# A change to a kernel

A Trainium2 kernel in raw Bass. Each change is traced through the code before it is run; then its result is given, and at the end why.

## The inputs

From the reference program:

~~~python
D_MODEL = 1024
BATCH = 1
SEQ = 512
DEPTH = 2
DEC_BATCH = 8
DEC_SEQ = 4
PAST_LEN = 4096
PAGE_SIZE = 128
D_MIX = D_MODEL
GROUP_WIDTH = D_MIX // 4
HEAD_DIM = 64
CONV_WIDTH = 4
EPS = 1e-6
SSD_WIDTH = GROUP_WIDTH
SSD_HEADS = SSD_WIDTH // HEAD_DIM
SSD_STATE = 64
SSD_GROUPS = 2
SSD_CONV_DIM = SSD_WIDTH + 2 * SSD_GROUPS * SSD_STATE
SSD_CHUNK = 64
RET_WIDTH = GROUP_WIDTH
RET_HEADS = RET_WIDTH // HEAD_DIM
RET_CHUNK = 64
ROPE_BASE = 10000.0
GLA_WIDTH = GROUP_WIDTH
GLA_HEADS = 4
GLA_KEY_WIDTH = GLA_WIDTH // 2
GLA_DK = GLA_KEY_WIDTH // GLA_HEADS
GLA_DV = GLA_WIDTH // GLA_HEADS
GLA_GATE_RANK = 16
GLA_GATE_TEMP = 16.0
GLA_CHUNK = 16
LRU_WIDTH = GROUP_WIDTH
LRU_BLOCKS = LRU_WIDTH // HEAD_DIM
LRU_BLOCK_DIM = HEAD_DIM
LRU_C = 8.0
D_FF = -(-8 * D_MODEL // (3 * 256)) * 256
IN_DIM = sum(IN_WIDTHS)
kernel_name = 'hybrid_parallel_heads_decode_step'
~~~

The reference program's inputs, by name, type and shape:

~~~text
x_prompt: float32 [1, 512, 1024]
x_sample: float32 [8, 4, 1024]
state_ssd_conv: float32 [2, 8, 3, 512]
state_ssd: float32 [2, 8, 4, 64, 64]
state_ret: float32 [2, 8, 4, 64, 64]
state_gla: float32 [2, 8, 4, 32, 64]
state_lru_conv: float32 [2, 8, 3, 256]
state_lru: float32 [2, 8, 256]
norm_mix: float32 [2, 1024]
w_in: float32 [2, 1024, 3092]
ssd_conv_w: float32 [2, 4, 512]
ssd_conv_b: float32 [2, 512]
ssd_dt_bias: float32 [2, 4]
ssd_a_log: float32 [2, 4]
ssd_d: float32 [2, 4]
ssd_norm: float32 [2, 256]
ret_norm: float32 [2, 256]
gla_w_gate2: float32 [2, 16, 128]
gla_b_gate: float32 [2, 128]
gla_norm: float32 [2, 256]
lru_conv_w: float32 [2, 4, 256]
lru_conv_b: float32 [2, 256]
lru_w_a: float32 [2, 4, 64, 64]
lru_b_a: float32 [2, 256]
lru_w_x: float32 [2, 4, 64, 64]
lru_b_x: float32 [2, 256]
lru_lambda: float32 [2, 256]
w_out: float32 [2, 1024, 1024]
norm_ffn: float32 [2, 1024]
w_gate: float32 [2, 1024, 2816]
w_up: float32 [2, 1024, 2816]
w_down: float32 [2, 2816, 1024]
norm_final: float32 [1024]
~~~

## The kernel

This version passes the check below. Parts that the changes do not touch are left out, as marked.

~~~python
from contextlib import ExitStack
import numpy as np
import concourse.bass as bass
from concourse import mybir
ALU = mybir.AluOpType
ACT = mybir.ActivationFunctionType
F32 = mybir.dt.float32
F32R = mybir.dt.float32r
P = 128
DM = 1024
KT = DM // P
DEPTH = 2
SEQ = 512
NSEQ = 8
SLEN = 4
# ... lines 16 to 21 stand in the diff
FT = DFF // P
CH = [(c, c * P, P) for c in range(SEQ // P)] + [(4, SEQ, NS)]
SAMPLE = 4
GDK = 32
CLAMP = 40.0 * 16.0
STREAM = 3 + SEQ + NSEQ * (3 + SLEN)
CW = STREAM - 3
IN_UNITS = [("misc", None), ("xbc", 256), ("xbc", 384), ("xbc", 512), ("xbc", 640), ("lx", 2836), ("lx", 2964),
# ... lines 30 to 33 left out
NIN = len(IN_UNITS)
OUT0 = NIN
FFN0 = OUT0 + KT
GROUP = KT
# ... lines 38 to 45 left out
def down_unit(g, m):
    return GROUP0[g] + 2 * GROUPS[g][1] + m
PLAIN = {u: u for u in range(FFN0)}
PLAIN |= {down_unit(g, m): FFN0 + KT * g + m for g in range(len(GROUPS)) for m in range(KT)}
DOWN_C = [2 * PLAIN[down_unit(g, 1)] + 1 for g in range(len(GROUPS))]
DOWN_A = [2 * PLAIN[down_unit(g, 2)] for g in range(len(GROUPS))]
# ... lines 52 to 59 left out
    for g, (first, n) in enumerate(GROUPS):
# ... lines 61 to 72 left out
STEPS = [(layer, *name) for layer in range(DEPTH) for name in ORDER]
# ... lines 74 to 82 left out
def low_by(j):
    layer, kind, i = STEPS[j]
    if kind == "unit":
        if (layer, i) in ((0, 0), (0, 1)):
# ... lines 87 to 97 left out
OUT_K = [0, 1, 6, 7, 4, 5, 2, 3]
# ... lines 99 to 101 left out
    at, out = 0, {}
# ... lines 103 to 162 left out
    def __init__(self, sem, per_layer, start=0):
        self.sem, self.per_layer, self.start = sem, per_layer, start
    def at(self, layer, n):
        return layer * self.per_layer + (self.start + n)
def trunk(nc, weights, params, consts, x, s_ssd, s_ret, s_gla, y, o_conv, o_ssd, o_ret, o_gla, o_lru,
          n_ssd, n_ret, n_gla):
    with ExitStack() as ctx:
        def sb(name, cols, dt=F32, parts=P):
            return ctx.enter_context(nc.sbuf_tensor(name, [parts, *cols], dt))
        def sem(name):
            return ctx.enter_context(nc.semaphore(name))
# ... lines 174 to 191 stand in the diff
        rstd = sb("rstd", [20])
# ... lines 193 to 207 stand in the diff
        D = sb("D", [4, P])
        st_stacks = sb("st_stacks", [4, P])
        qt = sb("qt", [2, 2, P])
        E = sb("E", [2, P])
        ge = sb("ge", [3, P])
        V, K, Vd = sb("V", [256]), sb("K", [256]), sb("Vd", [256])
        S0 = sb("S0", [1024])
        S1 = Vx[:, 0:1024]
        sq = Vx[:, 1024:1024 + 2 * TOK].rearrange("p (t n) -> p t n", t=2)
        st_vx, st_wide = Vx[:, 1024:1536], Vx[:, 1536:2048]
        st_k, st_q, st_kl, st_a = (st_stacks[:, i, :] for i in range(4))
        st_p, st_v, st_d, st_o = PT[:, 0, 0:NS], V[:, 0:64], V[:, 64:64 + NS], V[:, P:P + 64]
        gqkc = sb("gqkc", [3, TOK])
# ... lines 221 to 226 stand in the diff
        conv_out = sb("conv_out", [6, 27])
        lru_last = sb("lru_last", [2, 1 + NSEQ])
        early = ExitStack()
        xbc = early.enter_context(nc.sbuf_tensor("xbc", [P, 4, TOK], F32))
        early.close()
        gh, gl = [None] * 4, [None] * 4
        gh[G_RET], gl[G_RET] = sb("gh_ret", [2, TOK], F32R), sb("gl_ret", [2, TOK], F32R)
        early = ExitStack()
        cbuf = early.enter_context(nc.sbuf_tensor("cbuf", [P, 3, STREAM], F32))
        ct = early.enter_context(nc.sbuf_tensor("ct", [P, 2, STREAM], F32))
# ... lines 237 to 242 stand in the diff
            gh[i], gl[i] = sb("gh_" + n, [2, TOK], F32R), sb("gl_" + n, [2, TOK], F32R)
        bank = [ctx.enter_context(nc.psum_tensor(f"bank{i}", [P, 512], F32)) for i in range(8)]
        dense, M = bank[0:3], bank[3:8]
        bank_a, bank_b, bank_c = M[0:2], M[2:4], M[4]
        first, second = slice(0, HALF), slice(HALF, TOK)
        def cst(name, parts=P, lo=0, n=None):
            at, w = CONST[name]
            return cs[0:parts, at + lo:at + (w if n is None else lo + n)]
        def exact(name, parts=P, lo=0, n=None):
            at, w = EXACT[name]
            return cx[0:parts, at + lo:at + (w if n is None else lo + n)]
        def par(layer, name, i=0, n=1):
            at, _ = PARAM[name]
            return pr[:, layer, at + i:at + i + n]
# ... lines 257 to 272 left out
        stored = sem("stored")
        STORES = 8 * 16
        h_new = signal("h_new", 2 * KT)
        h_squared = signal("h_squared", 2 * KT, KT)
        xl_done = signal("xl_done", KT, KT)
        x_part, x_summed, x_sum_hi, x_ready = (
            signal(n, w) for n, w in (("x_part", KT), ("x_summed", KT), ("x_sum_hi", KT), ("x_ready", 2 * KT)))
# ... lines 280 to 285 left out
        p1_taken, u2_taken, u3_taken, a_taken, b_read, b_taken, c_taken = (
            signal(n, FT) for n in ("p1_taken", "u2_taken", "u3_taken", "a_taken", "b_read", "b_taken", "c_taken"))
# ... lines 288 to 308 left out
        ret_a, ret_bin, ret_b, ret_s = (signal(n, 5) for n in ("ret_a", "ret_bin", "ret_b", "ret_s"))
# ... lines 310 to 321 left out
        x_rounded, exact_done = sem("x_rounded"), sem("exact_done")
        y_final, y_stored = sem("y_final"), sem("y_stored")
        def operand(k):
            return gh[k // 2][:, k % 2, :], gl[k // 2][:, k % 2, :]
        def samples(row, first, n=SLEN):
            return row[:, 3 + SEQ:STREAM].rearrange("p (b l) -> p b l", b=NSEQ)[:, :, first:first + n]
        def dense_bank(layer, q):
            return (M[BORROWED[q]] if q in BORROWED else dense[(layer * (2 * NPLAIN) + q) % 3])[:, 0:HALF]
        def norm_banks(i):
            return (dense[2], dense[0], dense[1]) if i == 0 else (M[4], M[0], M[1])
        def step(layer, kind, i):
            return layer * NSTEP + STEP[kind, i]
        def raw_cols(n, lo=0, width=KT * P):
            return raw[:, RAW_SLOT[n] * KT * P + lo:RAW_SLOT[n] * KT * P + lo + width]
        def place(j):
            return slice(BLOCK0[j] % RING * BLOCK, (BLOCK0[j] % RING + WIDE[j]) * BLOCK)
        def sum_cols(kind):
            return wsum[:, SUM_PLACE[kind] * BLOCK:(SUM_PLACE[kind] + 1) * BLOCK]
        def weight_cols(j):
            layer, kind, i = STEPS[j]
            if kind == "unit":
                return layer * NUNIT + i, 0, KT * P
# ... lines 344 to 349 stand in the diff
        @block.sync
        def _(sp):
            def load(n):
                sp.dma_start(raw_cols(n), weights[n]).then_inc(raw_loaded[RAW_SLOT[n]], 16)
# ... lines 354 to 364 left out
            for n in range(4, ALL):
# ... lines 366 to 373 left out
                else:
                    p = next(p for p in range(FT) if u - gate_unit(p) in (0, 1))
                    sp.wait_ge(hi_done, step(layer, "P3" if u > gate_unit(p) else "P2", p) + 1)
# ... lines 377 to 386 left out
            sp.wait_ge(stored, DEPTH * STORES)
        @block.gpsimd
        def _(pool):
            for j in range(2, len(STEPS)):
                layer, kind, i = STEPS[j]
                if LOW_BY[j] == FROM_HBM:
                    n, lo, width = weight_cols(j)
# ... lines 394 to 396 left out
                elif LOW_BY[j] == ON_POOL:
                    whole = raw_cols(layer * NUNIT + i) if kind == "unit" else sum_cols(kind)
                    pool.wait_ge(hi_done, j + 1)
                    nc.gpsimd.tensor_tensor(wl[:, place(j)], whole, wh[:, place(j)].bitcast(F32),
                                            ALU.subtract).then_inc(lo_pool, 1)
        @block.scalar
        def _(act):
            a = nc.scalar.activation
            def hi_first(j):
                act.wait_ge(raw_loaded[j], 16)
                a(wh[:, place(j)], raw_cols(j), ACT.Copy).then_inc(hi_done, 1)
            def hi_block(j, negated_before=False):
                layer, kind, i = STEPS[j]
                if kind in SUM_PLACE:
                    act.wait_ge(sum_made.sem, sum_made.at(layer, 3 * i + SUM_MADE[kind]))
                    whole = sum_cols(kind)
                else:
                    n, lo, width = weight_cols(j)
                    act.wait_ge(raw_loaded[RAW_SLOT[n]], RAW_LOADS[n])
                    whole = raw_cols(n, lo, width)
                if LOW_BY[j] == FROM_HBM and not negated_before:
                    a(wl[:, place(j)], whole, ACT.Copy, scale=-1.0).then_inc(negated, 1)
                a(wh[:, place(j)], whole, ACT.Copy).then_inc(hi_done, 1)
            def negate_after(j, ahead):
                act.wait_ge(product_done, PRODUCTS[j])
                n, lo, width = weight_cols(ahead)
                act.wait_ge(raw_loaded[RAW_SLOT[n]], RAW_LOADS[n])
                a(wl[:, place(ahead)], raw_cols(n, lo, width), ACT.Copy, scale=-1.0).then_inc(negated, 1)
            def hi_after(j, negated_before=False):
                layer, kind, i = STEPS[j]
                if kind == "unit":
# ... lines 428 to 432 left out
            def next_operand(layer, i, m, gain):
                act.wait_ge(h_new.sem, h_new.at(layer, i * KT + m + 1))
                if m >= 3:
                    act.wait_ge(sq_added.sem, sq_added.at(layer, i * (KT - 2) + m - 2))
                square = a(sq[:, m % 2, :] if m else sq_sum[:], h[:, m, :], ACT.Square)
# ... lines 438 to 444 stand in the diff
                if k:
# ... lines 446 to 461 stand in the diff
                act.wait_ge(mean_done.sem, mean_done.at(layer, i + 1))
                a(rstd[:, 0:5], rstd[:, 0:5], ACT.Sqrt).then_inc(root_done.sem, 1)
            act.dma_start(tz[:, 0, 0:KT], consts[:, NCONST:NCONST + KT]).then_inc(gain_loaded, 16)
            hi_first(0)
# ... lines 466 to 472 stand in the diff
                    act.wait_ge(sq_added.sem, m - 2)
                a(sq[:, m % 2, :] if m else sq_sum[:], h[:, m, :], ACT.Square).then_inc(h_squared.sem, 1)
            hi_first(2)
# ... lines 476 to 480 left out
            for layer in range(DEPTH):
                if layer == 0:
                    act.dma_start(pg[:], params[layer][:, GATES_AT:]).then_inc(gates_loaded.sem, 16)
                def dt(_=None):
                    act.wait_ge(params_loaded, 16 * DEPTH)
                    a(ssd_rate[:], par(layer, "a_log", 0, 5), ACT.Exp)
# ... lines 487 to 489 left out
                    a(sp_e[:], sp_a[:], ACT.Exp, scale=-1.0).then_inc(sp_exp.sem, 1)
                def silu_conv(t):
                    act.wait_ge(conv_done.sem, conv_done.at(layer, t + 1))
                    a(xbc[:, t, 0:SEQ], ct[:, t % 2, 0:SEQ], ACT.Silu)
                    a(by_sequence(xbc[:, t, SEQ:TOK]), samples(ct[:, t % 2, :], 0), ACT.Silu).then_inc(conv_silu.sem, 1)
                def ssd_a_(c):
                    act.wait_ge(ssd_a.sem, ssd_a.at(layer, c + 1))
                    if c == SAMPLE:
                        a(st_e[:, 0:2 * NSEQ + 1], M[1][:, 0:2 * NSEQ + 1], ACT.Exp)
                        a(st_e[:, 2 * NSEQ + 1:], M[1][:, 2 * NSEQ + 1:2 * NSEQ + 2], ACT.Exp,
                          scale=-1.0).then_inc(ssd_e.sem, 1)
# ... lines 501 to 504 left out
                    a(K[:, 0:P], M[1][:, 384:512], ACT.Copy).then_inc(ssd_k.sem, 1)
                def gla_copies(c):
                    act.wait_ge(gla_a.sem, gla_a.at(layer, c + 1))
                    a(V[:], M[1][:, 0:256], ACT.Copy)
                    a(K[:, 0:P], M[1][:, 256:384], ACT.Copy).then_inc(gla_kv.sem, 1)
# ... lines 510 to 514 left out
                def ret_a_(c):
                    if c < SAMPLE:
                        act.wait_ge(ret_a.sem, ret_a.at(layer, c + 1))
                        a(V[:], M[3][:, 256:512], ACT.Copy).then_inc(ret_v.sem, 1)
                def lru_gates(_=None):
# ... lines 520 to 530 left out
                    for t in range(2):
                        a(lru_u[t][:, 0:CW], lru_m[t][:, 0:CW], ACT.Tanh, scale=lru_pos[:, t:t + 1]).then_inc(lru_sig.sem, 1)
# ... lines 533 to 535 left out
                def gla_gate(_=None):
# ... lines 537 to 544 left out
                    a(tz[:, 1, :], tz[:, 1, :], ACT.Ln, bias=1.0).then_inc(gla_ge.sem, 1)
                def gla_pre_(c):
# ... lines 547 to 555 left out
                    a(ge[:, 0:2, 0:n], ge[:, 0:2, 0:n], ACT.Exp, scale=s).then_inc(gla_exp.sem, 1)
# ... lines 557 to 571 left out
                def high(i, g, t, src):
                    act.wait_ge(y_out.sem, y_out.at(layer, i + 1))
                    a(gh[g][:, t, :], src, ACT.Copy).then_inc(y_hi.sem, 1)
# ... lines 575 to 584 left out
                def ret_squares(_=None):
                    act.wait_ge(cent_mm.sem, cent_mm.at(layer, 1))
                    a(sq[:, 1, 0:SEQ], M[1][:], ACT.Square).then_inc(cent_second.sem, 1)
# ... lines 588 to 590 left out
                    a(sq[:, :, SEQ:TOK], rv[:, :, SEQ:TOK], ACT.Square).then_inc(n_sq.sem, 1)
                def rotate_send(i):
                    act.wait_ge(rot_in.sem, rot_in.at(layer, 2 * i + 2))
                    for q in range(4):
                        to, of = slice(32 * q, 32 * q + 32), slice(32 * (q ^ 1), 32 * (q ^ 1) + 32)
                        act.dma_start((tz if i else rv)[to], (rq if i else rk)[of]).then_inc(rot_sent.sem, 16)
# ... lines 597 to 606 left out
                for s in range(2 * NIN):
# ... lines 608 to 621 left out
                    for name, *args in SLOTS.get(s, []):
                        if name in stages:
                            stages[name](*args)
                        if (name, *args) == ("ssd_b", SAMPLE):
                            act.wait_ge(ssd_s.sem, ssd_s.at(layer, 5))
                            act.dma_start(o_ssd[layer], S_ssd[:]).then_inc(stored, 16)
                            act.dma_start(n_ssd[layer], S1).then_inc(stored, 16)
                            act.dma_start(o_conv[layer], conv_out[:]).then_inc(stored, 16)
                            act.dma_start(S0[:, 0:512], s_gla[layer]).then_inc(s0_loaded.sem, 16)
                        if (name, *args) == ("ret_b", 2):
                            act.wait_ge(lru_free.sem, lru_free.at(layer, 2))
                            act.dma_start(o_lru[layer], lru_last[:]).then_inc(stored, 16)
                        if (name, *args) == ("gla_b", SAMPLE):
                            act.wait_ge(gla_s.sem, gla_s.at(layer, 5))
                            act.dma_start(o_gla[layer], S_gla[:]).then_inc(stored, 16)
                            act.dma_start(n_gla[layer], S1[:, 0:512]).then_inc(stored, 16)
                            act.dma_start(S0[:], s_ret[layer]).then_inc(s0_loaded.sem, 16)
                        if (name, *args) == ("ret_b", SAMPLE):
                            act.wait_ge(ret_s.sem, ret_s.at(layer, 5))
                            act.dma_start(o_ret[layer], S_ret[:]).then_inc(stored, 16)
                            act.dma_start(n_ret[layer], S1).then_inc(stored, 16)
# ... lines 643 to 645 left out
                def take_p1(p):
                    act.wait_ge(product_done, PRODUCTS[step(layer, "P1", p)])
                    act.wait_ge(c_taken.sem, c_taken.at(layer, p))
                    a(p1[:], bank_a[p % 2][:, 0:HALF], ACT.Copy).then_inc(p1_taken.sem, 1)
                def take_u2(p):
# ... lines 651 to 653 left out
                    a(u2[:, p % 2, :], bank_a[p % 2][:, 0:HALF], ACT.Copy).then_inc(u2_taken.sem, 1)
                def take_u3(p):
                    act.wait_ge(product_done, PRODUCTS[step(layer, "P7", p)])
                    act.wait_ge(b_read.sem, b_read.at(layer, p))
                    a(u3[:], bank_a[p % 2][:, 0:HALF], ACT.Copy).then_inc(u3_taken.sem, 1)
                def silu(p):
                    act.wait_ge(gate_out.sem, gate_out.at(layer, p + 1))
                    a(tz[:, p % 2, :], tz[:, p % 2, :], ACT.Silu).then_inc(gate_silu.sem, 1)
                def act_high(p):
                    act.wait_ge(act_out.sem, act_out.at(layer, p + 1))
                    a(operand(p % GROUP)[0], up[:], ACT.Copy).then_inc(act_hi.sem, 1)
                for m in range(KT):
                    next_part(layer, m)
                    if m == KT - 1:
                        take_p1(0)
                    if m % 2:
                        sums_hi(layer, m // 2)
                    hi_after(step(layer, "unit", OUT0 + m))
                root(layer, 0)
                for g, (p0, n) in enumerate(GROUPS):
                    for p in range(p0, p0 + n):
# ... lines 675 to 678 left out
                        if p == 0:
                            a(zero[:], zero[:], ACT.Silu)
                            negate_after(step(layer, "P2", 0), step(layer, "P3", 0))
                        hi_after(step(layer, "P1", p))
                        hi_after(step(layer, "P2", p), p == 0)
# ... lines 684 to 705 left out
                    for m in range(KT):
                        hi_after(step(layer, "unit", down_unit(g, m)))
                        if p == FT - 1:
                            next_operand(layer, 1, m, lambda m: par(layer, "norm_next", m))
                root(layer, 1)
                act.wait_ge(stored, (layer + 1) * STORES)
        @block.vector
        def _(dve):
            v = nc.vector
            tt, ts, stt, copy = v.tensor_tensor, v.tensor_scalar, v.scalar_tensor_tensor, v.tensor_copy
# ... lines 716 to 723 left out
            def rms_copies(layer, i):
                _, prompt, sample = norm_banks(i)
                dve.wait_ge(rs_spread.sem, rs_spread.at(layer, i + 1))
                copy(rs_bcast[:, 0:SEQ], prompt[:])
                copy(rs_bcast[:, SEQ:TOK], sample[:, 0:NS])
# ... lines 729 to 734 left out
                if 0 < m < KT - 1:
                    dve.drain()
                    tt(sq_sum[:], sq_sum[:], sq[:, m % 2, :], ALU.add).then_inc(sq_added.sem, 1)
            def xl_tile(layer, i, m, gain):
# ... lines 739 to 745 stand in the diff
            v.memset(rstd[:], 1.0)
            v.memset(log_a[:], 0.0)
            v.memset(ones[:], 1.0)
            v.memset(zero[:], 0.0)
            dve.drain()
            dve.wait_ge(hi_done, 1)
# ... lines 752 to 758 stand in the diff
            for m in range(1, KT - 1):
                dve.wait_ge(h_squared.sem, m + 1)
                add_squares(m)
            dve.wait_ge(exact_loaded, 16)
            copy(cx[:], S1[:, 0:NEXACT]).then_inc(exact_done, 1)
            rms_rstd(0, -1)
            for layer in range(DEPTH):
                def take(u, half):
                    q = 2 * PLAIN[u] + half
                    dve.wait_ge(dense_done, layer * (2 * NPLAIN) + (q + 1))
                    return dense_bank(layer, q), slice(half * HALF, (half + 1) * HALF)
                def conv(t, half):
                    u, slot = 1 + t, t % 3
                    acc, cols = take(u, half)
                    row = cbuf[:, slot, :]
                    if half == 0:
                        if t == 0:
                            dve.wait_ge(params_loaded, 16 * DEPTH)
                        v.memset(row[:, 0:3], 0.0)
                        copy(samples(row, 0, 3), par(layer, "history", t * 24, 24).rearrange("p (b l) -> p b l", b=NSEQ))
                        tt(row[:, 3:3 + HALF], acc, rs_bcast[:, cols], ALU.mult).then_inc(dense_free.sem, 1)
                        return
                    n = SEQ - HALF
                    tt(row[:, 3 + HALF:3 + SEQ], acc[:, 0:n], rs_bcast[:, HALF:SEQ], ALU.mult)
                    tt(samples(row, 3), by_sequence(acc[:, n:HALF]), by_sequence(rs_bcast[:, SEQ:TOK]),
                       ALU.mult).then_inc(dense_free.sem, 1)
                    dve.drain()
                    copy(conv_out[:, t, 0:3], row[:, SEQ:SEQ + 3])
                    copy(conv_out[:, t, 3:27].rearrange("p (b l) -> p b l", b=NSEQ), samples(row, 4, 3))
                    if t < 4:
                        taps(t)
                def taps(t):
                    row = cbuf[:, t % 3, :]
                    w, b = ("ssd_conv_w", par(layer, "ssd_conv_b", t)) if t < 4 else ("lru_conv_w", par(layer, "lru_conv_b", t - 4))
# ... lines 793 to 795 left out
                    ts(out, row[:, 0:CW], par(layer, w, 4 * (t % 4)), b, ALU.mult, ALU.add)
# ... lines 797 to 800 left out
                def evacuate(u, half):
# ... lines 802 to 806 left out
                    acc, cols = take(u, half)
# ... lines 808 to 817 left out
                    first = [n for n, _ in IN_UNITS].index(name)
                    dst = {"gk": gqkc[:, 1:2, :], "gv": gv, "rk": rk, "rq": rq, "rv": rv, "z": tz, "rg": ret_gate,
                           "gr": tz, "ly": tz}[name][:, u - first, cols]
                    tt(dst, acc, rs_bcast[:, cols], ALU.mult).then_inc(dense_free.sem, 1)
# ... lines 822 to 936 left out
                def lru_scan(t):
# ... lines 938 to 941 left out
                    stt(lru_m[t][:, 0:CW], lru_m[t][:, 0:CW], 1.0, lru_u[t][:, 0:CW], ALU.add, ALU.mult).then_inc(lru_prod.sem, 1)
# ... lines 943 to 989 left out
                def gla_a_(c):
                    _, off, n = CH[c]
                    dve.wait_ge(gla_a.sem, gla_a.at(layer, c + 1))
                    if c == SAMPLE:
# ... lines 994 to 1000 left out
                        dve.wait_ge(stored, layer * STORES + 48)
# ... lines 1002 to 1057 left out
                def ret_b_(c):
                    _, off, n = CH[c]
                    dve.wait_ge(ret_b.sem, ret_b.at(layer, c + 1))
                    if c == SAMPLE:
                        for t in range(2):
                            copy(rv[:, t, off:off + n], M[2 + t][:, 0:n])
                        dve.wait_ge(stored, layer * STORES + 96)
                        for t in range(2):
                            cols = slice(512 * t, 512 * t + 512)
                            stt(S1[:, cols], S0[:, cols], cst("ret_last_s")[:, t:t + 1], M[t][:], ALU.mult, ALU.add)
                    else:
                        copy(rv[:, :, off:off + n], M[3][:, 0:256].rearrange("p (t i) -> p t i", t=2))
                        for t in range(2):
                            cols = slice(64 * t, 64 * t + 64)
# ... lines 1072 to 1091 left out
                def low(i, g, t, src):
                    dve.wait_ge(y_hi.sem, y_hi.at(layer, i + 1))
                    tt(gl[g][:, t, :], src, gh[g][:, t, :].bitcast(F32), ALU.subtract).then_inc(y_lo.sem, 1)
# ... lines 1095 to 1113 left out
                def gla_out(t):
                    dve.wait_ge(gate_act.sem, gate_act.at(layer, 5 + t))
                    tt(tz[:, t, :], tz[:, t, :], gv[:, t, :], ALU.mult).then_inc(y_out.sem, 1)
# ... lines 1117 to 1156 left out
                def add_to_h(u, m):
                    for half in range(2):
                        acc, cols = take(u, half)
                        ins = tt(h[:, m, cols], h[:, m, cols], acc, ALU.add)
                        ins.then_inc(dense_free.sem, 1)
                def weight_sums(p):
# ... lines 1163 to 1166 left out
                    tt(wsum[:, 0:2 * BLOCK], raw_cols(n + 1), raw_cols(n, BLOCK), ALU.subtract).then_inc(sum_made.sem, 1)
# ... lines 1168 to 1171 left out
                def last_sum(p):
                    dve.drain()
                    tt(sum_cols("P4"), raw_cols(layer * NUNIT + gate_unit(p), 0, BLOCK), sum_cols("P6"),
                       ALU.subtract).then_inc(sum_made.sem, 1)
                def sum_low(kind, p):
                    j = step(layer, kind, p)
                    dve.wait_ge(hi_done, j + 1)
# ... lines 1179 to 1186 stand in the diff
                    dve.wait_ge(x_part.sem, x_part.at(layer, odd + 1))
                    stt(x_sum[:, 0, :], h[:, even, second], par(layer, "norm_ffn", even), u2[:, 1, :], ALU.mult, ALU.add)
                    dve.drain()
                    tt(x_sum[:, 3, :], x_sum[:, 0, :], u2[:, 0, :], ALU.subtract).then_inc(x_summed.sem, 1)
                    stt(x_sum[:, 1, :], h[:, even, second], neg_gain[:, even:even + 1], u2[:, 0, :], ALU.mult, ALU.add)
                    dve.drain()
                    stt(x_sum[:, 2, :], h[:, odd, first], par(layer, "norm_ffn", odd), x_sum[:, 3, :], ALU.mult,
# ... lines 1194 to 1200 stand in the diff
                for m in range(KT):
                    add_to_h(OUT0 + m, m)
                    dve.drain().then_inc(h_new.sem, 1)
                    if m > 1:
                        dve.wait_ge(h_squared.sem, h_squared.at(layer, m))
# ... lines 1206 to 1225 left out
                def gate_sum(p):
                    dve.wait_ge(product_done, PRODUCTS[step(layer, "P2", p)])
                    dve.wait_ge(p1_taken.sem, p1_taken.at(layer, p + 1))
                    tt(tz[:, p % 2, first], bank_c[:, 0:HALF], p1[:], ALU.add).then_inc(c_taken.sem, 1)
                    dve.drain()
                def gate_first(p):
                    tt(tz[:, p % 2, first], tz[:, p % 2, first], rs_bcast[:, first], ALU.mult)
# ... lines 1233 to 1238 left out
                def gate_second(p):
                    dve.wait_ge(product_done, PRODUCTS[step(layer, "P4", p)])
                    tt(tz[:, p % 2, second], bank_a[p % 2][:, 0:HALF], rs_bcast[:, second], ALU.mult).then_inc(a_taken.sem, 1)
                    dve.drain().then_inc(gate_out.sem, 1)
                def up_second(p):
                    dve.wait_ge(u3_taken.sem, u3_taken.at(layer, p + 1))
                    dve.drain()
                    tt(up[:, second], bank_b[p % 2][:, 0:HALF], u3[:], ALU.add).then_inc(b_read.sem, 1)
                def product(p):
# ... lines 1248 to 1250 left out
                    tt(up[:, first], bank_b[p % 2][:, 0:HALF], u2[:, p % 2, :], ALU.add).then_inc(b_taken.sem, 1)
                    dve.drain()
                    tt(up[:], up[:], tz[:, p % 2, :], ALU.mult).then_inc(act_out.sem, 1)
                def product_low(p):
                    dve.wait_ge(act_hi.sem, act_hi.at(layer, p + 1))
                    hi, lo = operand(p % GROUP)
                    tt(lo, up[:], hi.bitcast(F32), ALU.subtract).then_inc(act_lo.sem, 1)
# ... lines 1258 to 1308 left out
            for m in range(KT):
                stt(h[:, m, :], h[:, m, :], par(layer, "norm_next", m), rs_bcast[:], ALU.mult, ALU.mult).then_inc(y_final, 1)
        @block.tensor
        def _(pe):
# ... lines 1313 to 1323 left out
            def last_squares(layer, i):
                pe.wait_ge(h_squared.sem, h_squared.at(layer, (i + 1) * KT))
# ... lines 1326 to 1336 left out
            for layer in range(DEPTH):
# ... lines 1338 to 1343 left out
                def unit_half(u, half, rhs, ks, before=None, steps=None):
                    q, j = 2 * PLAIN[u] + half, step(layer, "unit", u)
                    steps = range(len(ks)) if steps is None else steps
                    if steps[0] == 0:
                        if q not in BORROWED:
# ... lines 1349 to 1355 stand in the diff
                            before(i)
# ... lines 1357 to 1374 stand in the diff
                    j = step(layer, kind, p)
                    b = {"P1": bank_a[p % 2], "P2": bank_c, "P3": bank_b[p % 2], "P5": bank_b[p % 2]}.get(kind, bank_a[p % 2])
                    if steps[0] == 0:
                        weights_ready(j)
                    for k in steps:
                        if fresh:
                            pe.wait_ge(x_ready.sem, x_ready.at(layer, 4 * k + {"P1": 1, "P2": 2, "P6": 3, "P5": 4}[kind]))
                        hi, lo = part(kind, k)
                        at = place(j).start + k * P
                        for pass_, (wt, xx) in enumerate(((wh, hi), (wh, lo), (wl, hi))):
                            ins = mm(b[:, 0:HALF], wt[:, at:at + P], xx,
                                     start=(kind in ("P1", "P2", "P5") and k == 0 and pass_ == 0),
                                     stop=(k == KT // 2 - 1 and pass_ == 2), skip_group_check=True)
                    if steps[-1] == KT // 2 - 1:
                        ins.then_inc(product_done, 1)
                def first_products(p):
# ... lines 1391 to 1395 left out
                    product("P2", p)
# ... lines 1397 to 1406 left out
                    if layer * FT + p >= 2:
                        pe.wait_ge(b_taken.sem, b_taken.at(layer, p - 1))
                    product("P5", p)
# ... lines 1410 to 1417 stand in the diff
                        mm(M[4][0:n, 4 * c:4 * c + 4], misc[32:36, off:off + n], cx[32:36, 32:36].bitcast(F32),
                           start=True, stop=True)
                    for d, hd in enumerate((0, 2, 1, 3)):
                        ins = mm(M[4][32 * d:32 * d + 32, 16:17], misc[32:36, SEQ:TOK], cx[32:36, 32 + hd:33 + hd].bitcast(F32),
# ... lines 1422 to 1431 left out
                def own_values(src, order):
                    for d, (e, t) in enumerate(order):
                        rows = slice(64 * e, 64 * e + 64)
                        ins = mm(M[0][32 * d:32 * d + 32, 160:224], src[rows, t, SEQ:TOK],
# ... lines 1436 to 1438 left out
                def sample_outputs(outs):
                    for d, out in enumerate(outs):
                        rows = slice(32 * d, 32 * d + 32)
                        mm(out, st_v[rows], st_p[rows], start=True, stop=False,
                           tile_position=(32 * d, out.base_partition()))
                    for d, out in enumerate(outs):
                        rows = slice(32 * d, 32 * d + 32)
                        mm(out, st_o[rows], exact("ident")[rows, rows].bitcast(F32), start=False, stop=True,
                           tile_position=(32 * d, out.base_partition()))
                def ssd_a_sample():
                    off = SEQ
# ... lines 1450 to 1614 left out
                def ret_b_(c):
# ... lines 1616 to 1633 left out
                    for hd in range(4):
                        t, e = hd // 2, hd % 2
                        cols = slice(64 * hd, 64 * hd + 64)
# ... lines 1637 to 1703 left out
                for s in range(2 * NIN):
                    def operand_ready(k):
                        pe.wait_ge(xl_done.sem, xl_done.at(layer, k + 1 - KT))
                    if s > 1:
                        unit_half(s // 2, s % 2, x_operand, range(KT))
                    elif s == 1 and layer == 0:
                        for k in range(KT):
                            for half in range(2):
                                unit_half(0, half, x_operand, range(KT), operand_ready, range(k, k + 1))
                    elif s == 1:
                        unit_half(0, 0, x_operand, range(KT), operand_ready, range(KT - 1))
                        square_sums(layer, -1)
                        last_squares(layer, -1)
                        unit_half(0, 1, x_operand, range(KT), operand_ready, range(KT - 1))
                        spread_rstd(layer, -1)
                        for half in range(2):
                            unit_half(0, half, x_operand, range(KT), operand_ready, range(KT - 1, KT))
# ... lines 1721 to 1726 left out
                    for name, *args in SLOTS.get(s, []):
                        if name in stages:
                            stages[name](*args)
                def result_ready(i):
# ... lines 1731 to 1740 stand in the diff
                product("P1", 0, fresh=True)
                if layer:
                    pe.wait_ge(c_taken.sem, c_taken.at(layer, 0))
                product("P2", 0, some, True)
# ... lines 1745 to 1751 left out
                product("P2", 0, rest, True)
# ... lines 1753 to 1756 left out
                for g, (p0, n) in enumerate(GROUPS):
# ... lines 1758 to 1764 left out
                        if p > p0:
                            product_3(p - 1)
                        product_5(p)
                        product_7(p)
# ... lines 1769 to 1775 stand in the diff
                    down(0, 1, range(n - 2))
                    down(1, 0, range(n - 2))
                    pe.wait_ge(c_taken.sem, c_taken.at(layer, p + 1))
                    down(1, 1, range(n - 2))
                    pe.wait_ge(a_taken.sem, a_taken.at(layer, p))
                    down(2, 0, range(n - 2))
                    for k in (n - 2, n - 1):
                        for m, half in ((0, 0), (0, 1), (1, 0), (1, 1), (2, 0)):
                            down(m, half, range(k, k + 1))
                    down(2, 1)
                    for m in range(3, KT):
                        for half in range(2):
                            down(m, half)
# ... lines 1789 to 1794 left out
def constants():
# ... lines 1796 to 1798 left out
        at, w = CONST[name] if name in CONST else EXACT[name]
# ... lines 1800 to 1812 left out
    scale = 64 ** -0.5
# ... lines 1814 to 1822 left out
    row = p % NS
# ... lines 1824 to 1858 left out
        for first in range(0, FT, GROUP):
# ... lines 1860 to 1939 left out
~~~

## The check

Each version is built for the chip and then run in the instruction-level simulator with its race detector on. The run must end, and the outputs must be finite and agree with the reference within bounds. A version can fail by a data race, a semaphore race, a deadlock, NaN or inf, wrong values, a read of memory that it has not written, or a refusal by the build. The simulator fills memory that was never written with NaN and refuses most reads of bytes that still belong to an earlier tile.

## Change 1, to the kernel above

~~~diff
--- before.py
+++ after.py
@@ -16,6 +16,7 @@
 NS = NSEQ * SLEN
 TOK = SEQ + NS
 HALF = TOK // 2
+PITCH = 320
 PAST = 4096
 EPS = 1e-6
 DFF = 2816
@@ -174,18 +175,16 @@
         def signal(name, per_layer, start=0):
             return Signal(sem(name), per_layer, start)
         h = sb("h", [KT, TOK])
-        xh, xl = sb("xh", [KT, TOK], F32R), sb("xl", [KT, TOK], F32R)
+        xh, xl = (sb(n, [KT, 2, PITCH], F32R)[:, :, :, 0:HALF] for n in ("xh", "xl"))
         raw = sb("raw", [RAWS * KT * P])
         wh, wl = sb("wh", [RING * BLOCK], F32R), sb("wl", [RING * BLOCK], F32R)
         cs = sb("cs", [NCONST])
         cx = sb("cx", [NEXACT], F32R)
         pr, pg = sb("pr", [DEPTH, GATES_AT]), sb("pg", [NPARAM - GATES_AT])
         rs_bcast = sb("rs_bcast", [TOK])
-        misc = sb("misc", [TOK], parts=64)
         sp_x, sp_a, sp_e, sp_z = (sb(n, [19]) for n in ("sp_x", "sp_a", "sp_e", "sp_z"))
         sp_2, sp_p, sp_m, sp_y = (sb(n, [19]) for n in ("sp_2", "sp_p", "sp_m", "sp_y"))
         ssd_rate, log_a, st_log_a = sb("ssd_rate", [5]), sb("log_a", [4, 32]), sb("st_log_a", [1])
-        cum_rows = sb("cum_rows", [SEQ], F32R)
         st_e, st_mask = sb("st_e", [2 * NSEQ + 2]), sb("st_mask", [NSEQ])
         lru_neg, lru_pos = sb("lru_neg", [2]), sb("lru_pos", [2])
         gla_last = sb("gla_last", [2, NSEQ])
@@ -193,15 +192,18 @@
         ones, zero = sb("ones", [1]), sb("zero", [1])
         sq_sum = sb("sq_sum", [TOK])
         PT = sq_sum[:, 0:4 * P].rearrange("p (h i) -> p h i", h=4)
+        early = ExitStack()
+        p1 = early.enter_context(nc.sbuf_tensor("p1", [P, HALF], F32))
+        early.close()
         S_ssd, S_gla, S_ret = sb("S_ssd", [P]), sb("S_gla", [P]), sb("S_ret", [P])
         Vx = sb("Vx", [1024 + 2 * TOK])
         neg_gain = sb("neg_gain", [KT])
         early = ExitStack()
-        sxh = early.enter_context(nc.sbuf_tensor("sxh", [P, 3, KT // 2, HALF], F32R))
-        sxl = early.enter_context(nc.sbuf_tensor("sxl", [P, 3, KT // 2, HALF], F32R))
+        sxh_rows = early.enter_context(nc.sbuf_tensor("sxh", [P, 3, KT // 2, PITCH], F32R))
+        sxl_rows = early.enter_context(nc.sbuf_tensor("sxl", [P, 3, KT // 2, PITCH], F32R))
+        sxh, sxl = sxh_rows[:, :, :, 0:HALF], sxl_rows[:, :, :, 0:HALF]
         wsum = early.enter_context(nc.sbuf_tensor("wsum", [P, 4 * BLOCK], F32))
         up = early.enter_context(nc.sbuf_tensor("up", [P, TOK], F32))
-        p1 = early.enter_context(nc.sbuf_tensor("p1", [P, HALF], F32))
         u2 = early.enter_context(nc.sbuf_tensor("u2", [P, 2, HALF], F32))
         u3 = early.enter_context(nc.sbuf_tensor("u3", [P, HALF], F32))
         early.close()
@@ -221,6 +223,9 @@
         ret_gate = gqkc[:, 0:2, :]
         gv = sb("gv", [2, TOK])
         rq, rk, rv = sb("rq", [2, TOK]), sb("rk", [2, TOK]), sb("rv", [2, TOK])
+        early = ExitStack()
+        cum_rows = early.enter_context(nc.sbuf_tensor("cum_rows", [P, SEQ], F32R))
+        early.close()
         hl = sb("hl", [2, STREAM])
         tz = sb("tz", [2, TOK])
         x_sum = tz[:].rearrange("p t n -> p (t n)").rearrange("p (s n) -> p s n", s=4)
@@ -237,6 +242,7 @@
         lru_0 = early.enter_context(nc.sbuf_tensor("lru_0", [P, 4, STREAM], F32))
         lru_x = early.enter_context(nc.sbuf_tensor("lru_x", [P, 2, STREAM], F32))
         early.close()
+        misc = lru_0[0:64, 0, 0:TOK]
         lru_g, lru_a = (lru_0[:, 0, :], ct[:, 0, :]), (lru_0[:, 1, :], ct[:, 1, :])
         lru_m, lru_u = (lru_0[:, 2, :], cbuf[:, 0, :]), (lru_0[:, 3, :], cbuf[:, 1, :])
         for n, i in (("ssd", G_SSD), ("gla", G_GLA), ("lru", G_LRU)):
@@ -344,6 +350,8 @@
             if kind == "P3":
                 return layer * NUNIT + gate_unit(i) + 1, BLOCK, BLOCK
             return layer * NUNIT + gate_unit(i), BLOCK if kind == "P1" else 0, BLOCK
+        def halves(row):
+            return row.rearrange("p (t n) -> p t n", t=2)
         def by_sequence(cols):
             return cols.rearrange("p (b l) -> p b l", b=NSEQ)
         block = ctx.enter_context(nc.Block())
@@ -438,7 +446,7 @@
                 if (layer, i) == (DEPTH - 1, 1):
                     square.then_inc(h_squared.sem, 1)
                     return
-                a(xh[:, m, :], h[:, m, :], ACT.Copy, scale=gain(m)).then_inc(h_squared.sem, 1)
+                a(xh[:, m], halves(h[:, m, :]), ACT.Copy, scale=gain(m)).then_inc(h_squared.sem, 1)
             def next_part(layer, m):
                 k, gain = m // 2, par(layer, "norm_ffn", m)
                 act.wait_ge(h_new.sem, h_new.at(layer, m + 1))
@@ -446,16 +454,16 @@
                     act.wait_ge(x_summed.sem, x_summed.at(layer, 2 * k))
                 if m % 2 == 0:
                     a(u2[:, 0, :], h[:, m, first], ACT.Copy, scale=gain)
-                    a(xh[:, m, first], h[:, m, first], ACT.Copy, scale=gain).then_inc(x_part.sem, 1)
+                    a(xh[:, m, 0], h[:, m, first], ACT.Copy, scale=gain).then_inc(x_part.sem, 1)
                 else:
                     a(u2[:, 1, :], h[:, m, second], ACT.Copy, scale=gain)
-                    a(xh[:, m, :], h[:, m, :], ACT.Copy, scale=gain).then_inc(x_part.sem, 1)
+                    a(xh[:, m], halves(h[:, m, :]), ACT.Copy, scale=gain).then_inc(x_part.sem, 1)
                 if m >= 3:
                     act.wait_ge(sq_added.sem, sq_added.at(layer, m - 2))
                 a(sq[:, m % 2, :] if m else sq_sum[:], h[:, m, :], ACT.Square).then_inc(h_squared.sem, 1)
             def sums_hi(layer, k):
                 act.wait_ge(x_summed.sem, x_summed.at(layer, 2 * k + 1))
-                a(xh[:, 2 * k, second], x_sum[:, 3, :], ACT.Copy).then_inc(x_sum_hi.sem, 1)
+                a(xh[:, 2 * k, 1], x_sum[:, 3, :], ACT.Copy).then_inc(x_sum_hi.sem, 1)
                 act.wait_ge(x_summed.sem, x_summed.at(layer, 2 * k + 2))
                 a(sxh[:, :, k, :], x_sum[:, 0:3, :], ACT.Copy).then_inc(x_sum_hi.sem, 1)
             def root(layer, i):
@@ -466,7 +474,7 @@
             act.wait_ge(gain_loaded, 16)
             for m in range(KT):
                 act.wait_ge(x_loaded[m // 2], 16)
-                a(xh[:, m, :], h[:, m, :], ACT.Copy, scale=tz[:, 0, m:m + 1]).then_inc(x_rounded, 1)
+                a(xh[:, m], halves(h[:, m, :]), ACT.Copy, scale=tz[:, 0, m:m + 1]).then_inc(x_rounded, 1)
             hi_first(1)
             for m in range(KT):
                 if m >= 3:
@@ -739,7 +747,7 @@
                 dve.wait_ge(h_squared.sem, h_squared.at(layer, i * KT + m + 1))
                 if (layer, i) == (DEPTH - 1, 1):
                     return add_squares(m)
-                stt(xl[:, m, :], h[:, m, :], gain, xh[:, m, :].bitcast(F32), ALU.mult,
+                stt(xl[:, m], halves(h[:, m, :]), gain, xh[:, m].bitcast(F32), ALU.mult,
                     ALU.subtract).then_inc(xl_done.sem, 1)
                 add_squares(m)
             v.memset(sp_x[:], 0.0).then_inc(dense_free.sem, 3)
@@ -752,7 +760,7 @@
             tt(wl[:, place(0)], raw_cols(0), wh[:, place(0)].bitcast(F32), ALU.subtract).then_inc(lo_vector, 1)
             for m in range(KT):
                 dve.wait_ge(x_rounded, m + 1)
-                stt(xl[:, m, :], h[:, m, :], tz[:, 0, m:m + 1], xh[:, m, :].bitcast(F32), ALU.mult,
+                stt(xl[:, m], halves(h[:, m, :]), tz[:, 0, m:m + 1], xh[:, m].bitcast(F32), ALU.mult,
                     ALU.subtract).then_inc(xl_done.sem, 1)
             dve.wait_ge(hi_done, 2)
             tt(wl[:, place(1)], raw_cols(1), wh[:, place(1)].bitcast(F32), ALU.subtract).then_inc(lo_vector, 1)
@@ -1179,8 +1187,8 @@
                     tt(wl[:, place(j)], sum_cols(kind), wh[:, place(j)].bitcast(F32), ALU.subtract).then_inc(lo_vector, 1)
                 def part_low(m):
                     dve.wait_ge(x_part.sem, x_part.at(layer, m + 1))
-                    cols = first if m % 2 == 0 else slice(0, TOK)
-                    stt(xl[:, m, cols], h[:, m, cols], par(layer, "norm_ffn", m), xh[:, m, cols].bitcast(F32), ALU.mult,
+                    parts = slice(0, 1) if m % 2 == 0 else slice(0, 2)
+                    stt(xl[:, m, parts], halves(h[:, m, :])[:, parts], par(layer, "norm_ffn", m), xh[:, m, parts].bitcast(F32), ALU.mult,
                         ALU.subtract).then_inc(x_ready.sem, 1)
                 def x_sums(k):
                     even, odd = 2 * k, 2 * k + 1
@@ -1194,7 +1202,7 @@
                         ALU.subtract).then_inc(x_summed.sem, 1)
                 def x_sums_low(k):
                     dve.wait_ge(x_sum_hi.sem, x_sum_hi.at(layer, 2 * k + 1))
-                    tt(xl[:, 2 * k, second], x_sum[:, 3, :], xh[:, 2 * k, second].bitcast(F32), ALU.subtract).then_inc(x_ready.sem, 1)
+                    tt(xl[:, 2 * k, 1], x_sum[:, 3, :], xh[:, 2 * k, 1].bitcast(F32), ALU.subtract).then_inc(x_ready.sem, 1)
                     dve.wait_ge(x_sum_hi.sem, x_sum_hi.at(layer, 2 * k + 2))
                     tt(sxl[:, :, k, :], x_sum[:, 0:3, :], sxh[:, :, k, :].bitcast(F32), ALU.subtract).then_inc(x_ready.sem, 1)
                 ts(neg_gain[:], par(layer, "norm_ffn", 0, KT), -1.0, None, ALU.mult)
@@ -1349,7 +1357,6 @@
                             pe.wait_ge(dense_free.sem, dense_free.at(layer, q + 1 - 3))
                         if half == 0:
                             weights_ready(j)
-                    cols = slice(half * HALF, (half + 1) * HALF)
                     bank_ = dense_bank(layer, q)
                     for i in steps:
                         if before is not None and half == 0:
@@ -1357,18 +1364,18 @@
                         hi, lo = rhs(ks[i])
                         at = place(j).start + i * P
                         for pass_, (wt, xx) in enumerate(((wh, hi), (wh, lo), (wl, hi))):
-                            ins = mm(bank_, wt[:, at:at + P], xx[:, cols], start=(i == 0 and pass_ == 0),
+                            ins = mm(bank_, wt[:, at:at + P], xx[:, half], start=(i == 0 and pass_ == 0),
                                      stop=(i == len(ks) - 1 and pass_ == 2))
                     if steps[-1] == len(ks) - 1:
                         ins.then_inc(dense_done, 1)
                 def part(kind, k):
                     if kind == "P1":
-                        return xh[:, 2 * k, first], xl[:, 2 * k, first]
+                        return xh[:, 2 * k, 0], xl[:, 2 * k, 0]
                     if kind in ("P2", "P4"):
-                        cols = first if kind == "P2" else second
-                        return xh[:, 2 * k + 1, cols], xl[:, 2 * k + 1, cols]
+                        half = 0 if kind == "P2" else 1
+                        return xh[:, 2 * k + 1, half], xl[:, 2 * k + 1, half]
                     if kind == "P6":
-                        return xh[:, 2 * k, second], xl[:, 2 * k, second]
+                        return xh[:, 2 * k, 1], xl[:, 2 * k, 1]
                     i = ("P5", "P7", "P3").index(kind)
                     return sxh[:, i, k, :], sxl[:, i, k, :]
                 def product(kind, p, steps=range(KT // 2), fresh=False):
@@ -1410,8 +1417,11 @@
                 def product_7(p):
                     pe.wait_ge(u2_taken.sem, u2_taken.at(layer, p + 1))
                     product("P7", p)
+                def g_operand(k):
+                    hi, lo = operand(k)
+                    return halves(hi), halves(lo)
                 def x_operand(k):
-                    return xh[:, k, :], xl[:, k, :]
+                    return xh[:, k], xl[:, k]
                 def dt(_=None):
                     pe.wait_ge(dt_out.sem, dt_out.at(layer, 1))
                     for c, off, n in CH[:SAMPLE]:
@@ -1731,10 +1741,10 @@
                     pe.wait_ge(y_lo.sem, y_lo.at(layer, i + 1))
                 for steps in (range(KT - 2), range(KT - 2, KT)):
                     for half in range(2):
-                        unit_half(OUT0, half, operand, OUT_K, result_ready, steps)
+                        unit_half(OUT0, half, g_operand, OUT_K, result_ready, steps)
                 for m in range(1, KT):
                     for half in range(2):
-                        unit_half(OUT0 + m, half, operand, OUT_K)
+                        unit_half(OUT0 + m, half, g_operand, OUT_K)
                 some, rest = range(KT // 2 - 1), range(KT // 2 - 1, KT // 2)
                 if layer:
                     pe.wait_ge(a_taken.sem, a_taken.at(layer, -1))
@@ -1769,7 +1779,7 @@
                     def ready(k):
                         pe.wait_ge(act_lo.sem, act_lo.at(layer, p0 + k + 1))
                     def down(m, half, steps=None):
-                        unit_half(down_unit(g, m), half, operand, range(n), ready if m == 0 else None, steps)
+                        unit_half(down_unit(g, m), half, g_operand, range(n), ready if m == 0 else None, steps)
                     down(0, 0, range(n - 2))
                     product_4(p)
                     product_3(p)
~~~

### Trace

1. The diff, in order.
- `PITCH = 320` is new. TOK = 544 and HALF = 272.
- `xh`, `xl` become [8, 2, 320] viewed as [8, 2, 272].
- `misc` and `cum_rows` lose their own allocations.
- `p1` moves into a stack opened after `sq_sum`/`PT` and closed before `S_ssd, S_gla, S_ret`.
- `sxh`, `sxl` get rows of 320 and are viewed at 272. `p1` leaves that stack.
- `cum_rows` is opened and closed just before `hl`.
- `misc` becomes `lru_0[0:64, 0, 0:TOK]`.
- `halves` is added. ScalarE and VectorE lines index `xh[:, m]`, `xh[:, m, 0]`, `xl[:, m, parts]`.
- `unit_half` takes `xx[:, half]`. `part`, `g_operand`, `x_operand` follow, and the output and down calls pass `g_operand`.

2. Shapes. `xh[:, m]` is [128, 2, 272], and `halves(h[:, m, :])` splits 544 columns into t = 0, 1 of 272. For m = 0, `parts = slice(0, 1)` gives [128, 1, 272] on all three operands; for m = 1 and m = 7, `slice(0, 2)` gives [128, 2, 272]. `x_sum[:, 3, :]` is 272 columns, matching `xh[:, 2 * k, 1]`. `sxh[:, :, k, :]` is [128, 3, 272], as is `x_sum[:, 0:3, :]`. These agree.

3. Matmul operands. Half 0 was columns 0..271 and half 1 was 272..543; `xx[:, half]` names the same values. For `g_operand`, `halves(hi)` splits a contiguous 544-column row. The moving operand is 272 contiguous elements into `dense_bank(...)[:, 0:HALF]`, 1088 bytes within one 2 KiB bank. Each printed `unit_half` call passes `x_operand` or `g_operand`, so none meets a flat [128, 544] operand. `part("P6", k)` picks row 2k half 1, written by `sums_hi` and `x_sums_low` at that same index.

4. Gap columns 272..319. Does anything read them? Every use is through the `0:HALF` view, so the unwritten gap is never an operand.

5. Space. `xh` and `xl` grow by 8 × 96 × 4 = 3072 bytes each, 6144 together. `misc` frees 2176 and `cum_rows` 2048. The overlay of `sxh` onward becomes 2 × 15360 + 8192 (with BLOCK 512) + 2176 + 2176 + 1088 = 44352 bytes. Over it lie D, st_stacks, qt (6144), E and ge (2560), V, K, Vd (3072), S0 (4096), gqkc (6528), gv (4352), rq, rk, rv (13056) and hl (4568): 44376. So `u3` ends 24 bytes before `hl` does, and `tz` is not touched. Net growth is 1920 bytes. The full total cannot be formed.

6. `cum_rows` over the start of `hl`, offset 39808 to 41856. It also meets `up` and `u2`. The FFN writers come after the whole mixing phase, and the next layer's mixing comes after the FFN's readers. Whether an SSD read of `cum_rows` can fall after the first write of `hl` depends on SLOTS and on lines left out. Open, not counted.

7. `misc` over `lru_0[:, 0, :]`, rows 0..63. `lru_g[0]` is the same row. PE reads `misc[32:36, ...]` in `dt`; the write that turns the row into `lru_g` and any later reader of `misc` are left out. The `gh_gla` overlay also crosses it. For layer 1, unit 0's evacuation follows `dense_done`, which follows PE's in-order reads of the previous down products. The LRU ordering stays unseen.

8. `p1` over the states. `S_ssd`, `S_gla`, `S_ret` are [P, 128] fp32: 512 bytes each, at offsets 0, 512, 1024 from where `p1` starts. `p1` is 272 × 4 = 1088 bytes. So it covers all of `S_ssd`, all of `S_gla`, and 64 bytes, 16 columns, of `S_ret`. Who still reads those when `take_p1(0)` writes?

9. The stores in layer 0. After `("ssd_b", SAMPLE)`: `o_ssd`, `n_ssd`, `o_conv`, 48 on `stored`. After `("ret_b", 2)`: `o_lru`, 16. After `("gla_b", SAMPLE)`: `o_gla`, `n_gla`, 32; these six stores make 96. After `("ret_b", SAMPLE)`: `act.dma_start(o_ret[layer], S_ret[:])` and `n_ret`, making 128 = STORES. VectorE's `ret_b_(SAMPLE)` has `dve.wait_ge(stored, layer * STORES + 96)`. The two last stores are issued only after `ret_s` reaches 5, which follows that stage, so 96 does mean the first six are complete. The DMA reads of `S_ssd` and `S_gla` are thereby ordered before `take_p1` through VectorE's later signals and ScalarE's waits.

10. The store of `S_ret` is not among those six. ScalarE issues it and goes on. Its next printed wait on `stored` is `act.wait_ge(stored, (layer + 1) * STORES)` after `root(layer, 1)`, past the whole FFN. Before it, at m = 7 of the `next_part` loop, `take_p1(0)` runs: it waits `product_done` for P1 and `c_taken.at(layer, 0)`, then `a(p1[:], bank_a[0][:, 0:HALF], ACT.Copy)`. P1 depends on `x_ready`, on the output units and the `y_lo` chain. Those follow `ret_s` and compute on `rv`, but none follows the completion of a DMA that only reads `S_ret`.

11. Does issue on ScalarE's own queue order it? The Trainium skill's DMA page says the ordering an author has is the completion semaphore, and that the transfer runs on separate SDMA engines. An earlier `dma_start` on the ScalarE queue therefore does not put its reads before a later ACTIVATE. Lines 643 to 645 and others are left out; no printed line waits for 128 before `take_p1`. In the old layout `p1` lay over the working buffers, away from `S_ret`, so no such wait was required there.

12. The same in layer 1: `stored` is waited to 256 only after that layer's FFN. In time the small store would usually land long before P1 completes, so values would likely come out right; the race detector needs an ordering edge, and none is printed.

13. Weighing. The re-pitching is consistent, and the space grows little. The strongest fault is the 64-byte overlap of `p1` with `S_ret`: a ScalarE write against the in-flight `o_ret` DMA read, present on every schedule and met first in layer 0. Steps 6 and 7 are possible hazards of the same class. A pass would rest on an unprinted wait on `stored` before `take_p1(0)`. The forecast is a data race.

Verdict before the run: it fails with a data race (chance of passing: 27 in 100).

### Result

The version failed with a data race.

~~~text
RaceCondition: Single-core race (core 0)
WRITE(p1) without proper synchronization with prior op READ(S_ret) that updates stored to 112, but this WRITE only waited on stored >= 96. The prior op is SDMA packets on HWDGE queue of Activation (qActDynamicHW) engines 0,1,2,3,4,5,6,7,8,9,10,11,12,13,14,15 (#21 on engine 0).
Prior Instruction I-1371 : ACT DMACopy wait:S[ret_s]>=5 out=[dt.float32@o_ret_set:[[128, 128], [1, 128]]] in=[dt.float32@S_ret_set:[[128, 128], [1, 128]]] queue=qActDynamicHW mode=Copy oob_is_err=True cce_op=AluOpType.bypass single_packet=False ant_dge_precooked=True  update:S[stored]+=16
Current Instruction I-1491 : ACT Activation wait:S[c_taken]>=0 out=[dt.float32@p1_set:[[272, 128], [1, 272]]] in=[dt.float32@bank3_set:[[512, 128], [1, 272]], 0, 1, 0] func=ActivationFunctionType.Copy  update:S[p1_taken]++1
~~~

## Trying a fix

Step 10 found this: I-1371 is the `o_ret` store, taking `stored` to 112; I-1491 is `take_p1(0)` in layer 0, ordered only after 96. Waiting for all 128 before the first `p1` write also covers `n_ret`, whose increments can mix with those of `o_ret`.

~~~diff
--- before.py
+++ after.py
@@ -653,4 +653,6 @@
                     act.dma_start(pg[:], params[layer + 1][:, GATES_AT:]).then_inc(gates_loaded.sem, 16)
                 def take_p1(p):
+                    if p == 0:
+                        act.wait_ge(stored, (layer + 1) * STORES)
                     act.wait_ge(product_done, PRODUCTS[step(layer, "P1", p)])
                     act.wait_ge(c_taken.sem, c_taken.at(layer, p))
~~~

Eight stores per layer give 128, and all are issued by ScalarE before `take_p1(0)`, so the wait can be met and orders every `S_ret` read before `p1`. The layout and space do not change. The check had reached the FFN of layer 0, which speaks for the `misc` and `cum_rows` overlays there; the crossing into layer 1, where FFN readers meet new mixing writes, remains the main risk. Chance of passing: 77 in 100.

The patched version passed the check.

The pass confirms that the wait orders the `o_ret` read before `p1` in both layers, and it shows no further fault; the patched version was not run on a chip. The patch cures the fault and undoes no line of the change. The overlap of `p1` with `S_ret` stays, so the order must be kept. The wait after `root(layer, 1)` is now redundant, since ScalarE has already waited for the same count.

## Why change 1 failed

The deciding rule is on the DMA page of the Trainium skill: only the full completion count tells that a DMA is done, and issue order on a queue does not. In the kernel before the change `p1` lay away from the states, over `rv` by the printed sizes, so it needed no such wait. A chip is exposed too: a late read would store `p1` values into `o_ret`, though the long gap makes that unlikely (not run).

The trace in hindsight. Steps 8 to 11 decided it, and they hold: the 64-byte overlap, the count known to ScalarE, and no completion wait before `take_p1(0)`.

Step 10's absence of a wait rested partly on left-out lines 643 to 645; the message settles it. Step 9's ordering of the first six stores, partly through unseen signals, agrees with the message's 96. The doubts of steps 6 and 7, `cum_rows` over `hl` and `misc` over `lru_0`, concern overlaps that the patched version keeps, and the check raised nothing there; the ordering lines stay unseen. Step 12's layer 1 case was not reported separately, and the patched version waits there too.

To carry over. When a buffer is moved onto bytes that a DMA stores from, check that its first writer is ordered after that store's full completion count on the semaphore. An earlier `dma_start` on the same engine does not put its reads before a later compute write, and a wait for fewer stores does not cover the last ones.
